# A change to a kernel

A Trainium2 kernel in Tile. Each change is traced through the code before it is run; then its result is given, and at the end why.

## The inputs

From the reference program:

~~~python
D_MODEL = 2048
BATCH = 1
SEQ = 256
DEPTH = 2
D_MIX = D_MODEL
D_SSM = D_MIX // 2
D_ATTN = D_MIX - D_SSM
SSM_GROUP = 16
N_SSM_GROUPS = D_SSM // SSM_GROUP
SSM_STATE = 64
ATTN_HEAD_DIM = 64
ATTN_V_DIM = 2 * ATTN_HEAD_DIM
N_ATTN_HEADS = D_ATTN // ATTN_V_DIM
QK_WIDTH = N_ATTN_HEADS * 2 * ATTN_HEAD_DIM
ROT_DIM = ATTN_HEAD_DIM // 4
ROPE_THETA = 500000.0
Q_BLOCK = 128
DT_MIN = 0.001
DT_MAX = 0.1
LN_EPS = 1e-5
RMS_EPS = 1e-5
DEEPNORM_ALPHA = (2.0 * DEPTH) ** 0.25
DEEPNORM_BETA = (8.0 * DEPTH) ** -0.25
PROJ_SIZES = (D_SSM, D_SSM, QK_WIDTH, QK_WIDTH, D_ATTN, D_ATTN)
D_IN_PROJ = sum(PROJ_SIZES)
PROJ_SPLITS = tuple(int(s) for s in np.cumsum(PROJ_SIZES)[:-1])
kernel_name = "hymba_s5_diffattn_deepnorm_encoder"
~~~

The reference program's inputs, by name, type and shape:

~~~text
x: float32 [1, 256, 2048]
ln_emb_g: float32 [2048]
ln_emb_b: float32 [2048]
w_in: float32 [2, 2048, 6144]
ssm_lam_re: float32 [2, 2, 64, 64]
ssm_lam_im: float32 [2, 2, 64, 64]
ssm_log_step: float32 [2, 2, 64]
ssm_b_re: float32 [2, 2, 64, 64, 16]
ssm_b_im: float32 [2, 2, 64, 64, 16]
ssm_c_re: float32 [2, 2, 64, 16, 64]
ssm_c_im: float32 [2, 2, 64, 16, 64]
ssm_d: float32 [2, 1024]
w_glu: float32 [2, 1024, 1024]
b_glu: float32 [2, 1024]
lambda_q1: float32 [2, 64]
lambda_k1: float32 [2, 64]
lambda_q2: float32 [2, 64]
lambda_k2: float32 [2, 64]
attn_norm_g: float32 [2, 128]
w_out: float32 [2, 2048, 2048]
ln_g: float32 [2, 2048]
ln_b: float32 [2, 2048]
~~~

## The kernel

This version passes the check below.

~~~python
import math
from contextlib import ExitStack
import concourse.bass as bass
import concourse.tile as tile
from concourse import mybir
from concourse._compat import with_exitstack
F32 = mybir.dt.float32
F32R = mybir.dt.float32r
AF = mybir.ActivationFunctionType
ALU = mybir.AluOpType
AX = mybir.AxisListType
D = 2048
S = 256
DEPTH = 2
G = 64
NK = 64
NH = 8
KT = 4
EPS = 1e-5
ALPHA = (2.0 * DEPTH) ** 0.25
TWO_PI = 2.0 * math.pi
MAGIC = 12582912.0
CW1 = 6.28125
CW2 = 1.9350051879882812e-3
CW3 = 3.0199159819567529e-7
C_ID, C_SEL, C_EYE, C_MF, C_MB, C_COS, C_SIN, C_HP, C_W = 0, 128, 192, 208, 209, 210, 466, 722, 723
RAW_BUFS = 4
SPLIT_AHEAD = 2
BUDGET = 1.45
@with_exitstack
def kernel_body(
    ctx: ExitStack,
    tc: tile.TileContext,
    x: bass.AP,
    ln_emb_g: bass.AP,
    ln_emb_b: bass.AP,
    w_in: bass.AP,
    ssm_lam_re: bass.AP,
    ssm_lam_im: bass.AP,
    ssm_log_step: bass.AP,
    ssm_b_re: bass.AP,
    ssm_b_im: bass.AP,
    ssm_c_re: bass.AP,
    ssm_c_im: bass.AP,
    ssm_d: bass.AP,
    w_glu: bass.AP,
    b_glu: bass.AP,
    lambda_q1: bass.AP,
    lambda_k1: bass.AP,
    lambda_q2: bass.AP,
    lambda_k2: bass.AP,
    attn_norm_g: bass.AP,
    w_out: bass.AP,
    ln_g: bass.AP,
    ln_b: bass.AP,
    consts: bass.AP,
    out: bass.AP,
):
    nc = tc.nc
    V, A, PE, GP, SY = nc.vector, nc.scalar, nc.tensor, nc.gpsimd, nc.sync
    mult, add, sub = ALU.mult, ALU.add, ALU.subtract
    sb = ctx.enter_context(tc.tile_pool(name="sb", bufs=1))
    pp = ctx.enter_context(tc.tile_pool(name="pp", bufs=1, space=bass.MemoryType.PSUM))
    def T(shape, tag, bufs=1, dt=F32):
        return sb.tile(shape, dt, tag=tag, name=tag, bufs=bufs)
    def PS(shape, tag, bufs):
        return pp.tile(shape, F32, tag=tag, name=tag, bufs=bufs)
    def tp_bank(shape):
        return PS(shape, "tp", 2)
    def ss_bank(shape):
        return PS(shape, "ss", 2)
    cst = T([128, C_W], "cst")
    SY.dma_start(cst, consts)
    ident = cst[:, C_ID:C_ID + 128]
    sel = cst[:, C_SEL:C_SEL + 64]
    eye = cst[:, C_EYE:C_EYE + 16]
    maskf = cst[:, C_MF:C_MF + 1]
    maskb = cst[:, C_MB:C_MB + 1]
    cos = cst[:, C_COS:C_COS + 256]
    sin = cst[:, C_SIN:C_SIN + 256]
    halfpi = cst[:, C_HP:C_HP + 1]
    mhalf = T([128, 2], "mhalf")
    GP.memset(mhalf, -0.5)
    xv = x[0].rearrange("(k j) d -> j k d", j=4)
    ov = out[0].rearrange("(k j) d -> j k d", j=4)
    xres = tc.dram_tile([S, D], F32, name="xres")
    rpart = tc.dram_tile([S, D], F32, name="rpart")
    u_dr = tc.dram_tile([1024, S], F32, name="u_dr")
    y_dr = tc.dram_tile([1024, S], F32, name="y_dr")
    tab_dr = tc.dram_tile([128, 5, 256], F32, name="tab_dr")
    tabs = {}
    jobs = []
    for l in range(DEPTH):
        for s in range(4):
            jobs += [(l, "in", 0, s), (l, "in", 1, s)]
        order = [2, 3]
        for hp in range(4):
            order += [8 + hp, 12 + hp, 16 + hp]
        order += list(range(20, 24)) + list(range(4, 8))
        for cb in order:
            jobs += [(l, "in", cb, s) for s in range(4)]
        for cb in range(8):
            jobs += [(l, "out", cb, 2), (l, "out", cb, 3)]
        for cb in range(4):
            jobs += [(l, "glu", cb, 0), (l, "glu", cb, 1)]
        for cb in range(8):
            jobs += [(l, "out", cb, 0), (l, "out", cb, 1)]
    raws, split = {}, {}
    def load(i):
        if i >= len(jobs):
            return
        l, kind, cb, s = jobs[i]
        src = {"in": w_in, "glu": w_glu, "out": w_out}[kind][l]
        raw = T([128, KT, 256], "raw", RAW_BUFS)
        SY.dma_start(
            raw,
            src[s * KT * 128:(s + 1) * KT * 128, cb * 256:(cb + 1) * 256].rearrange("(k p) c -> p k c", p=128),
        )
        raws[i] = raw
    def do_split(i):
        if i >= len(jobs):
            return
        raw = raws.pop(i)
        wh = T([128, KT, 256], "wh", SPLIT_AHEAD + 1, F32R)
        wl = T([128, KT, 256], "wl", SPLIT_AHEAD + 1, F32R)
        A.copy(wh, raw)
        V.tensor_tensor(wl, raw, wh.bitcast(F32), sub)
        split[i] = (wh, wl)
    def mm3(o, lh, ll, rh, rl, first, last):
        PE.matmul(o, lhsT=lh, rhs=rh, start=first, stop=False, skip_group_check=True)
        PE.matmul(o, lhsT=lh, rhs=rl, start=False, stop=False, skip_group_check=True)
        PE.matmul(o, lhsT=ll, rhs=rh, start=False, stop=last, skip_group_check=True)
    class Pair:
        def __init__(self):
            self.h = [T([128, 8, 256], f"xh{i}", 1, F32R) for i in range(1)]
            self.l = [T([128, 8, 256], f"xl{i}", 1, F32R) for i in range(1)]
        def more(self):
            self.h.append(T([128, 8, 256], "xh1", 1, F32R))
            self.l.append(T([128, 8, 256], "xl1", 1, F32R))
        def hi(self, kt):
            return self.h[kt // 8][:, kt % 8]
        def lo(self, kt):
            return self.l[kt // 8][:, kt % 8]
    def ln_tiles():
        h = T([128, 16 * 65 * 8], "H")
        r = h[:, 0:4096].rearrange("p (i d) -> p i d", i=2)
        return r, h[:, 4096:6144], h[:, 6144:8192]
    def load_gb(gt, bt, gsrc, bsrc):
        SY.dma_start(gt, gsrc.unsqueeze(0).to_broadcast([128, D]))
        SY.dma_start(bt, bsrc.unsqueeze(0).to_broadcast([128, D]))
    def ln_stats(r, i, c, st):
        V.bn_stats(st[:, i, c, :], r[:, i, c * 512:(c + 1) * 512])
    def ln_finish(r, gt, bt, st, dst):
        ms, rs = [], []
        for i in range(2):
            mv = T([128, 2], "mv", 2)
            V.bn_aggr(mv, st[:, i].rearrange("p c s -> p (c s)"))
            rstd = T([128, 1], "rstd", 2)
            GP.tensor_scalar(rstd, mv[:, 1:2], EPS, None, add)
            GP.tensor_tensor(rstd, rstd, mhalf[:, 0:1], ALU.pow)
            ms.append(mv)
            rs.append(rstd)
        X = None
        if dst is None:
            X = Pair()
            X.more()
        for c in range(4):
            cs = slice(c * 512, (c + 1) * 512)
            for i in range(2):
                V.scalar_tensor_tensor(r[:, i, cs], r[:, i, cs], ms[i][:, 0:1], gt[:, cs], sub, mult)
                V.scalar_tensor_tensor(r[:, i, cs], r[:, i, cs], rs[i], bt[:, cs], mult, add)
            if dst is None:
                SY.dma_start(xres[:, cs].rearrange("(i p) d -> p i d", p=128), r[:, :, cs])
                for k2 in range(2):
                    t = tp_bank([128, 2, 256])
                    for k in range(2):
                        kt = c * 4 + k2 * 2 + k
                        for i in range(2):
                            PE.transpose(t[:, k, i * 128:(i + 1) * 128], r[:, i, kt * 128:(kt + 1) * 128], ident)
                    kt = c * 4 + k2 * 2
                    h, lo_ = X.h[kt // 8][:, kt % 8:kt % 8 + 2], X.l[kt // 8][:, kt % 8:kt % 8 + 2]
                    A.copy(h, t)
                    V.tensor_tensor(lo_, t, h.bitcast(F32), sub)
            else:
                for j in range(4):
                    SY.dma_start(dst[j][:, cs], r[64 * (j % 2):64 * (j % 2) + 64, j // 2, cs])
        return X
    def ssm_tables():
        W = T([128, 14, 128], "a8", 3)
        tab = T([128, 16, 128], "a8", 3)
        lr, li, zr, zi, n, t0, sn, cn, ar, ai, nr, cr, ci, t1 = [W[:, i, :] for i in range(14)]
        ls = T([128, 2], "p_ls")
        for l in range(2):
            ps = slice(64 * l, 64 * l + 64)
            SY.dma_start(lr[ps].rearrange("g (d p) -> g d p", d=2), ssm_lam_re[l].rearrange("d g p -> g d p"))
            SY.dma_start(li[ps].rearrange("g (d p) -> g d p", d=2), ssm_lam_im[l].rearrange("d g p -> g d p"))
            for d in range(2):
                SY.dma_start(ls[ps, d:d + 1], ssm_log_step[l, d].unsqueeze(1))
        step = T([128, 2], "p_st")
        A.activation(step, ls, AF.Exp)
        for d in range(2):
            dsl = slice(64 * d, 64 * d + 64)
            V.tensor_scalar(zr[:, dsl], lr[:, dsl], step[:, d:d + 1], None, mult)
            V.tensor_scalar(zi[:, dsl], li[:, dsl], step[:, d:d + 1], None, mult)
        mag = t1
        A.activation(mag, zr, AF.Exp)
        V.tensor_scalar(n, zi, 1.0 / TWO_PI, MAGIC, mult, add)
        V.tensor_scalar(n, n, MAGIC, None, sub)
        for cw in (CW1, CW2, CW3):
            V.scalar_tensor_tensor(zi, n, -cw, zi, mult, add)
        V.tensor_scalar(zi, zi, 3.1415925, -3.1415925, ALU.min, ALU.max)
        A.activation(sn, zi, AF.Sin)
        A.activation(t0, zi, AF.Abs)
        A.activation(cn, t0, AF.Sin, bias=halfpi, scale=-1.0)
        V.tensor_tensor(ar, mag, cn, mult)
        V.tensor_tensor(ai, mag, sn, mult)
        V.tensor_scalar(nr, ar, 1.0, None, sub)
        den = zr
        V.tensor_tensor(den, lr, lr, mult)
        V.tensor_tensor(t0, li, li, mult)
        V.tensor_tensor(den, den, t0, add)
        V.tensor_tensor(cr, nr, lr, mult)
        V.tensor_tensor(t0, ai, li, mult)
        V.tensor_tensor(cr, cr, t0, add)
        V.tensor_tensor(ci, ai, lr, mult)
        V.tensor_tensor(t0, nr, li, mult)
        V.tensor_tensor(ci, ci, t0, sub)
        V.reciprocal(den, den)
        V.tensor_tensor(tab[:, 0, :], cr, den, mult)
        V.tensor_tensor(tab[:, 4, :], ci, den, mult)
        def cmul(dr, di, pr, pi, qr, qi):
            V.tensor_tensor(dr, pr, qr, mult)
            V.tensor_tensor(t0, pi, qi, mult)
            V.tensor_tensor(dr, dr, t0, sub)
            V.tensor_tensor(di, pr, qi, mult)
            V.tensor_tensor(t0, pi, qr, mult)
            V.tensor_tensor(di, di, t0, add)
        for m in range(1, 4):
            cmul(tab[:, m, :], tab[:, 4 + m, :], tab[:, m - 1, :], tab[:, 3 + m, :], ar, ai)
        V.tensor_copy(tab[:, 8, :], ar)
        V.tensor_copy(tab[:, 12, :], ai)
        for m in range(1, 4):
            cmul(tab[:, 8 + m, :], tab[:, 12 + m, :], tab[:, 7 + m, :], tab[:, 11 + m, :], ar, ai)
        for l in range(2):
            tt = T([128, 5, 256], "tab" if l == 0 else "kx")
            tv = tt[:, 0:4, :].rearrange("p t (g j) -> p t g j", j=4)
            lv = tt[:, 4, :].rearrange("p (v o r g) -> p v o r g", v=2, o=16, r=2)
            ls_ = slice(64 * l, 64 * l + 64)
            for q in range(4):
                t = tp_bank([128, 4, 64])
                for j in range(4):
                    PE.transpose(t[:, j, :], tab[ls_, 4 * q + j, :], ident[ls_, ls_])
                for half in range(2):
                    hs = slice(64 * half, 64 * half + 64)
                    src = t[hs].rearrange("p j g -> p g j")
                    if (half == 0) == (q < 2):
                        src = src[:, :, ::-1]
                    A.copy(tv[hs, q], src)
                if q >= 2:
                    src = t[:, 3, :].rearrange("p (o g) -> p o g", g=4)
                    A.copy(lv[:, q - 2, :, 0, :], src)
                    A.mul(lv[:, q - 2, :, 1, :], src, 1.0 if q == 2 else -1.0)
            if l == 0:
                tabs[0] = tt
            else:
                SY.dma_start(tab_dr, tt)
    cz = [T([128, 2, 8, 32], f"cz{i}") for i in range(2)]
    lt = [T([128, 8, 4, 16], f"lt{i}") for i in range(1)]
    for t in cz + lt:
        GP.memset(t, 0.0)
    class Ssm:
        pass
    ssm = {}
    def ssm_load(l):
        z = ssm[l] = Ssm()
        z.ublocks = 0
        if l == 0:
            z.tab = tabs[0]
        else:
            z.tab = T([128, 5, 256], "tab")
            SY.dma_start(z.tab, tab_dr)
        nat = T([128, 2, 1024], "a8", 3)
        for ri, src in enumerate((ssm_b_re, ssm_b_im)):
            SY.dma_start(nat[64 * ri:64 * ri + 64], src[l].rearrange("d g p c -> g d (p c)"))
        cn = T([128, 2, 8, 128], "a8", 3)
        for ri, src in enumerate((ssm_c_re, ssm_c_im)):
            for d in range(2):
                SY.dma_start(
                    cn[:, ri, :, 64 * d:64 * d + 64],
                    src[l, d].rearrange("(o g) c p -> (g c) o p", o=8),
                )
        z.dd = T([128, 16], "dd")
        GP.memset(z.dd, 0.0)
        for gi in range(4):
            SY.dma_start(
                z.dd[32 * gi:32 * gi + 16, :],
                ssm_d[l].rearrange("(q g c) -> g c q", g=4, c=16)[gi],
            )
        yield 0.0, 2
        z.B = T([128, 2, 64, 16], "bh")
        z.C = T([128, 2, 64, 16], "c8")
        natv = nat.rearrange("q d (p c) -> q (d p) c", c=16)
        Bv = z.B.rearrange("p r g c -> p (r g) c")
        for q in range(4):
            t = tp_bank([128, 4, 128])
            for c in range(4):
                PE.transpose(t[:, c, :], natv[:, :, 4 * q + c], ident)
            A.copy(Bv[:, :, 4 * q:4 * q + 4], t.rearrange("p c g -> p g c"))
            yield 0.0, 1
        Cv = z.C.rearrange("p r (o g) c -> p r o (g c)", o=8)
        for ri in range(2):
            for q in range(2):
                t = tp_bank([128, 4, 128])
                for o in range(4):
                    PE.transpose(t[:, o, :], cn[:, ri, 4 * q + o, :], ident)
                A.mul(Cv[:, ri, 4 * q:4 * q + 4, :], t, 1.0 if ri == 0 else -1.0)
                yield 0.0, 1
    def part(w, z, o, tr, M, m0, m1, op, r):
        gs = slice(8 * o, 8 * o + 8)
        x2 = T([128, 8, 4, 16], "x2")
        for dst, a, m in ((x2, tr + 1, m1), (w[:, r], tr, m0)):
            t = z.tab[:, a, 32 * o:32 * o + 32].rearrange("p (g j) -> p g j", j=4)
            V.tensor_tensor(dst, t.unsqueeze(3).to_broadcast([128, 8, 4, 16]),
                            M[:, m, gs, :].unsqueeze(2).to_broadcast([128, 8, 4, 16]), mult)
        V.tensor_tensor(w[:, r], w[:, r], x2, op)
    def ssm_in(l):
        z = ssm[l]
        z.H = T([128, 16 * 65 * 8], "H").rearrange("p (q k r g) -> p q k r g", q=16, r=2, g=4)
        z.kx = T([128, 16, 7, 16], "kx")
        z.U = T([128, 32, 64], "a8", 3)
        ws = {}
        def wt(o, ri):
            return z.H[:, 2 * o + ri, 0:64].rearrange("p k r g -> p (k r g)").rearrange("p (a b) -> p a b", a=4)
        def trans(o, ri):
            t = tp_bank([128, 4, 128])
            for pr in range(4):
                PE.transpose(t[:, pr, :], ws[o][:, ri, 2 * pr:2 * pr + 2].rearrange("p g j c -> p (g j c)"), ident)
            A.copy(wt(o, ri), t)
        def kernels(o):
            w, c_ = ws[o], cz[o % 2]
            k_ps = tp_bank([128, 2, 64])
            for g in range(8):
                for ri in range(2):
                    gi = g % 4
                    PE.matmul(k_ps[32 * gi:32 * gi + 32, g // 4, :], lhsT=c_[:, ri, g, :],
                              rhs=w[:, ri, g].rearrange("p j c -> p (j c)"),
                              start=ri == 0, stop=ri == 1, tile_position=(0, 32 * gi))
            kx = z.kx[:, 2 * o:2 * o + 2].rearrange("p q m c -> p q (m c)")
            A.activation(kx[:, :, 0:64], k_ps, AF.Copy, scale=maskf)
            A.activation(kx[:, :, 64:112], k_ps[:, :, 16:64], AF.Copy, scale=maskb)
            V.scalar_tensor_tensor(kx[:, :, 48:64], k_ps[:, :, 0:16], maskb, kx[:, :, 48:64], mult, add)
        def states(o):
            ps = []
            for g2 in range(2):
                rows = slice(64 * g2, 64 * g2 + 64)
                s_ = ss_bank([128, 2, 4, 64])
                ps.append(s_)
                for ri in range(2):
                    w = wt(o, ri)
                    for pr in range(4):
                        u = z.U[rows, 4 * o + pr, :]
                        for d in range(2):
                            ds = slice(64 * d, 64 * d + 64)
                            PE.matmul(s_[ds, ri, pr, :], lhsT=w[rows, pr, ds],
                                      rhs=u if d == 0 else u[:, ::-1], start=True, stop=True)
            for g2 in range(2):
                for q in range(2):
                    A.copy(z.H[:, 2 * o + q, 1:65, :, g2::2].rearrange("p k r g -> p r g k"),
                           ps[g2][:, :, 2 * q:2 * q + 2, :])
        done = 0
        for o in range(10):
            if o < 8:
                w = ws[o] = T([128, 2, 8, 4, 16], "w4", 2)
                part(w, z, o, 0, z.B, 0, 1, sub, 0)
                gs = slice(8 * o, 8 * o + 8)
                GP.tensor_copy(cz[o % 2][0:64, :, :, 0:16], z.C[0:64, :, gs, :])
                GP.tensor_copy(cz[o % 2][64:128, :, :, 16:32], z.C[64:128, :, gs, :])
            if 0 < o <= 8:
                trans(o - 1, 1)
                kernels(o - 1)
            yield 1.8, 1
            if o < 8:
                part(ws[o], z, o, 0, z.B, 1, 0, add, 1)
                trans(o, 0)
            while done < o and done < 2 * z.ublocks:
                states(done)
                done += 1
                yield 1.8 if done == 1 else 0.3, 1
            if o == 8:
                kd = z.kx[:, :, 3, :]
                t = T([128, 16, 16], "x2")
                V.tensor_tensor(t, eye.unsqueeze(1).to_broadcast([128, 16, 16]),
                                z.dd.unsqueeze(2).to_broadcast([128, 16, 16]), mult)
                V.tensor_tensor(kd, kd, t, add)
            yield 1.8, 1
        while done < 8:
            if done < 2 * z.ublocks:
                states(done)
                done += 1
            yield 0.1, 1
        GP.memset(z.H[:, :, 0], 0.0)
    def ssm_scan(l):
        z = ssm[l]
        lam = z.tab[:, 4, :].rearrange("p (v q e) -> p v q e", v=2, q=16)
        for s in range(1, 64):
            h = z.H[:, :, s].rearrange("p q r g -> p q (r g)")
            nx = z.H[:, :, s + 1]
            a = T([128, 2, 16, 2, 4], "sa", 2)
            V.tensor_tensor(a.rearrange("p v q r g -> p v q (r g)"), lam,
                            h.unsqueeze(1).to_broadcast([128, 2, 16, 8]), mult)
            V.tensor_tensor(a[:, 0], a[:, 0], nx, add)
            V.tensor_tensor(nx, a[:, 0], a[:, 1, :, ::-1, :], add)
            yield 0.72, 0
    def ssm_out(l):
        z = ssm[l]
        y4s = {}
        hcs = T([128, 2, 2, 2, 4, 64], "bh")
        z.yT = z.yh = None
        selv = sel.rearrange("p (a b c) -> p a b c", a=2, b=2)
        ws = {}
        lps = {}
        def toep(o):
            lp = tp_bank([128, 2, 4, 2, 16])
            for q in range(2):
                kx = z.kx[:, 2 * o + q].rearrange("p m c -> p (m c)")
                for j in range(4):
                    for g2 in range(2):
                        PE.matmul(lp[64 * g2:64 * g2 + 64, q, j], lhsT=kx[:, 16 * (3 - j):16 * (3 - j) + 64],
                                  rhs=selv[:, :, g2, :], start=True, stop=True)
            for q in range(2):
                for g2 in range(2):
                    rows = slice(64 * g2, 64 * g2 + 64)
                    A.copy(lt[0][rows, 4 * q + g2:4 * q + 4:2], lp[rows, q].rearrange("p j g c -> p g j c"))
        def outputs(o):
            yp = ss_bank([128, 4, 64])
            w, hc = ws[o], hcs[:, o % 2]
            for g in range(8):
                dst = yp[64 * (g % 2):64 * (g % 2) + 64, g // 2, :]
                for ri in range(2):
                    PE.matmul(dst, lhsT=w[:, ri, g].rearrange("p j c -> p (j c)"),
                              rhs=hc[:, g // 4, ri, g % 4, :], start=ri == 0, stop=False)
                PE.matmul(dst, lhsT=lt[0][:, g].rearrange("p j c -> p (j c)"),
                          rhs=z.U[:, 4 * o + g // 2, :], start=False, stop=True)
            if o % 2 == 0:
                y4s[o // 2] = T([128, 8, 64], "ub", 2)
            A.copy(y4s[o // 2][:, 4 * (o % 2):4 * (o % 2) + 4, :], yp)
        yv = y_dr.rearrange("(q g c) (j k) -> g j c q k", g=2, c=16, j=4)
        def ready(n):
            for g2 in range(2):
                for j in range(4):
                    SY.dma_start(yv[g2, j][:, 8 * n:8 * n + 8], y4s[n][64 * g2 + 16 * j:64 * g2 + 16 * j + 16])
        def load_y():
            z.yT = T([128, 8, 256], "a8", 3)
            for n in range(2):
                SY.dma_start(z.yT[:, 4 * n:4 * n + 4],
                             y_dr[512 * n:512 * n + 512].rearrange("(o p) t -> p o t", p=128))
        def split_y():
            z.yh = T([128, 8, 256], "bh", 1, F32R)
            z.yl = T([128, 8, 256], "c8", 1, F32R)
            for c in range(4):
                cs = slice(2 * c, 2 * c + 2)
                A.activation(z.yT[:, cs], z.yT[:, cs], AF.Gelu_apprx_tanh)
            for c in range(4):
                cs = slice(2 * c, 2 * c + 2)
                A.copy(z.yh[:, cs], z.yT[:, cs])
                V.tensor_tensor(z.yl[:, cs], z.yT[:, cs], z.yh[:, cs].bitcast(F32), sub)
        for o in range(9):
            if o < 8:
                w = ws[o] = T([128, 2, 8, 4, 16], "w4", 2)
                part(w, z, o, 2, z.C, 0, 1, add, 0)
                for q in range(2):
                    hc = hcs[:, o % 2, q]
                    src = z.H[:, 2 * o + q, 0:64]
                    A.copy(hc[0:64], src[0:64].rearrange("p k r g -> p r g k"))
                    A.copy(hc[64:128], src[64:128, ::-1].rearrange("p k r g -> p r g k"))
            if o > 0:
                outputs(o - 1)
                if o % 2 == 0:
                    ready(o // 2 - 1)
            yield 1.8, 1
            if o < 8:
                part(ws[o], z, o, 2, z.C, 1, 0, sub, 1)
                toep(o)
                yield 1.8, 1
        load_y()
        yield 0.0, 2
        split_y()
        yield 2.0, 0
    swap = list(range(8, 16)) + list(range(0, 8)) + list(range(16, 32))
    def lam_of(l):
        t = T([128, 4, 64], "lv", 1)
        for i, src in enumerate((lambda_q1, lambda_k1, lambda_q2, lambda_k2)):
            SY.dma_start(t[:, i, :], src[l:l + 1, :].to_broadcast([128, 64]))
        tv = t.rearrange("p (m k) d -> p m k d", m=2)
        V.tensor_tensor(tv[:, :, 0, :], tv[:, :, 0, :], tv[:, :, 1, :], mult)
        s2 = T([128, 2], "ls2", 2)
        V.tensor_reduce(s2, tv[:, :, 0, :], AX.X, add)
        e2 = T([128, 2], "le2", 2)
        A.activation(e2, s2, AF.Exp)
        neg = T([128, 1], "nlam", 2)
        init = 0.8 - 0.6 * math.exp(-0.3 * l)
        V.scalar_tensor_tensor(neg, e2[:, 1:2], -init, e2[:, 0:1], add, sub)
        gs = T([128, 1], "gsc", 2)
        SY.dma_start(gs, attn_norm_g[l].unsqueeze(1))
        V.tensor_scalar(gs, gs, 1.0 - init, None, mult)
        return neg, gs
    def rotary(ps, tag, scale, store):
        qs = T([128, 2, 256], "qs")
        A.activation(qs, ps, AF.Copy, scale=scale)
        yield 0.0, 1
        sh = T([128, 2, 256], "sh")
        qr = store[tag] = T([128, 2, 256], tag)
        cb = cos.unsqueeze(1).to_broadcast([128, 2, 256])
        sb_ = sin.unsqueeze(1).to_broadcast([128, 2, 256])
        V.stream_shuffle(sh, qs, swap)
        V.tensor_tensor(qr, qs, cb, mult)
        yield 1.2, 1
        V.tensor_tensor(sh, sh, sb_, mult)
        V.tensor_tensor(qr, qr, sh, add)
        yield 1.2, 0
    def head(hp, h, store, v, oT, neg, gsc):
        if h:
            yield 0.0, 3
        qr, kr = store["qr"], store["kr"]
        sc = PS([128, 2, 2, 256], "sc", 1)
        for m in range(2):
            rows = slice(64 * m, 64 * m + 64)
            for i in range(2):
                PE.matmul(sc[:, m, i, :], lhsT=qr[rows, h, i * 128:(i + 1) * 128], rhs=kr[rows, h, :],
                          start=True, stop=True)
        yield 0.0, 1
        mx = T([128, 4], "mx", 2)
        V.tensor_reduce(mx, sc.rearrange("p m i k -> p (m i) k"), AX.X, ALU.max, negate=True)
        e = T([128, 2, 2, 256], "e4")
        sm = T([128, 4], "sm", 2)
        for m in range(2):
            for i in range(2):
                c = 2 * m + i
                A.activation(e[:, m, i, :], sc[:, m, i, :], AF.Exp, bias=mx[:, c:c + 1], accum_out=sm[:, c:c + 1])
        yield 1.2, 1
        rc = T([128, 4], "rc", 2)
        V.reciprocal(rc, sm)
        V.scalar_tensor_tensor(rc[:, 2:4], sm[:, 0:2], neg, rc[:, 2:4], mult, mult)
        for i in range(2):
            V.scalar_tensor_tensor(e[:, 0, i, :], e[:, 1, i, :], rc[:, 2 + i:3 + i], e[:, 0, i, :], mult, add)
        yield 0.9, 1
        tw = tp_bank([128, 2, 256])
        for i in range(2):
            for k in range(2):
                PE.transpose(tw[:, k, i * 128:(i + 1) * 128], e[:, 0, i, k * 128:(k + 1) * 128], ident)
        wT = T([128, 2, 256], "wT")
        A.copy(wT, tw)
        yield 0.0, 1
        o = ss_bank([128, 2, 128])
        for i in range(2):
            for k in range(2):
                PE.matmul(o[:, i, :], lhsT=wT[:, k, i * 128:(i + 1) * 128], rhs=v[:, k, h * 128:(h + 1) * 128],
                          start=k == 0, stop=k == 1)
        ms = T([128, 2], "ms", 2)
        sq = T([128, 2, 128], "sq")
        for i in range(2):
            A.activation(sq[:, i, :], o[:, i, :], AF.Square, scale=rc[:, i:i + 1], accum_out=ms[:, i:i + 1])
        GP.tensor_scalar(ms, ms, 1.0 / 128.0, EPS, mult, add)
        GP.tensor_tensor(ms, ms, mhalf, ALU.pow)
        GP.tensor_tensor(ms, ms, rc[:, 0:2], mult)
        on = T([128, 2, 128], "on")
        for i in range(2):
            A.activation(on[:, i, :], o[:, i, :], AF.Copy, scale=ms[:, i:i + 1])
        yield 0.0, 1
        t = tp_bank([128, 256])
        for i in range(2):
            PE.transpose(t[:, i * 128:(i + 1) * 128], on[:, i, :], ident)
        A.activation(oT[:, 2 * hp + h, :], t, AF.Copy, scale=gsc)
        yield 0.0, 0
    lanes = []
    clock = [0, 0.0]
    class Lane:
        def __init__(self, gen, prio, after=None):
            self.gen, self.prio, self.at, self.done, self.after = gen, prio, 0, False, after
            lanes.append(self)
            lanes.sort(key=lambda a: a.prio)
        def one(self):
            try:
                cost, gap = next(self.gen)
            except StopIteration:
                self.done = True
                lanes.remove(self)
                return 0.0
            self.at = clock[0] + gap
            return cost
        def ready(self):
            return self.at <= clock[0] and (self.after is None or self.after.done)
    def side(budget):
        clock[0] += 1
        clock[1] = min(clock[1] + budget, budget)
        moved = True
        while moved and clock[1] > 0:
            moved = False
            for a in list(lanes):
                if clock[1] > 0 and a.ready() and not a.done:
                    clock[1] -= a.one()
                    moved = True
                    break
    def finish(lane):
        while not lane.done:
            if lane.after is not None:
                finish(lane.after)
            lane.one()
    r, gt, bt = ln_tiles()
    for j in range(4):
        SY.dma_start(r[64 * (j % 2):64 * (j % 2) + 64, j // 2, :], xv[j])
    load_gb(gt, bt, ln_emb_g, ln_emb_b)
    for i in range(RAW_BUFS):
        load(i)
    st = T([128, 2, 4, 6], "st")
    for i in range(2):
        for c in range(4):
            ln_stats(r, i, c, st)
    for i in range(SPLIT_AHEAD):
        do_split(i)
        load(RAW_BUFS + i)
    X = ln_finish(r, gt, bt, st, None)
    ssm_tables()
    ji = 0
    def step(fn, budget=BUDGET):
        nonlocal ji
        do_split(ji + SPLIT_AHEAD)
        load(ji + SPLIT_AHEAD + RAW_BUFS)
        wh, wl = split.pop(ji)
        fn(wh, wl)
        ji += 1
        side(budget)
    def acc_bank():
        return PS([128, 2, 256], "acc", 2)
    def sub_step(acc, s, hi, lo, k0, k1, tok_major=False, budget=BUDGET):
        def fn(wh, wl):
            for m in range(2):
                ms = slice(m * 128, (m + 1) * 128)
                for k in range(KT):
                    kt = s * KT + k
                    first, last = m == 0 and kt == k0, kt == k1
                    if tok_major:
                        mm3(acc[:, m, :], hi(kt)[:, ms], lo(kt)[:, ms], wh[:, k, :], wl[:, k, :], first, last)
                    else:
                        mm3(acc[:, m, :], wh[:, k, ms], wl[:, k, ms], hi(kt), lo(kt), first, last)
        step(fn, budget)
    def block(hi, lo, n=4, tok_major=False):
        acc = acc_bank()
        for s in range(n):
            sub_step(acc, s, hi, lo, 0, n * KT - 1, tok_major)
        return acc
    l_load = Lane(ssm_load(0), 1)
    for l in range(DEPTH):
        finish(l_load)
        z = ssm[l]
        l_in = Lane(ssm_in(l), 3)
        uview = u_dr.rearrange("(q g c) (j k) -> g j c q k", g=2, c=16, j=4)
        l_in.one()
        def u_done(b, acc):
            ub = T([128, 2, 256], "ub", 2)
            A.copy(ub, acc)
            SY.dma_start(u_dr[256 * b:256 * b + 256].rearrange("(o p) t -> p o t", p=128), ub)
            for g2 in range(2):
                for j in range(4):
                    SY.dma_start(z.U[64 * g2 + 16 * j:64 * g2 + 16 * j + 16, 8 * b:8 * b + 8],
                                 uview[g2, j][:, 8 * b:8 * b + 8])
            z.ublocks = b + 1
        hi, lo = X.hi, X.lo
        acc2 = [acc_bank(), acc_bank()]
        for s in range(4):
            for b in range(2):
                sub_step(acc2[b], s, hi, lo, 0, 15)
                if s == 3:
                    u_done(b, acc2[b])
        for b in (2, 3):
            u_done(b, block(hi, lo))
        neg, gsc = lam_of(l)
        l_scan = Lane(ssm_scan(l), 5, after=l_in)
        oT = T([128, 8, 256], "a8", 3)
        store = {}
        heads = []
        for hp in range(4):
            acc = block(hi, lo)
            for a in heads:
                finish(a)
            rq = Lane(rotary(acc, "qr", 0.125, store), 0)
            rq.one()
            acc = block(hi, lo)
            finish(rq)
            rk = Lane(rotary(acc, "kr", 1.0, store), 0)
            rk.one()
            acc = block(hi, lo, tok_major=True)
            v = T([128, 2, 256], "v", 2)
            A.copy(v, acc)
            finish(rk)
            if hp == 0:
                l_out = Lane(ssm_out(l), 4, after=l_scan)
            heads = [Lane(head(hp, h, store, v, oT, neg, gsc), 1 + 0.1 * h) for h in range(2)]
        for b in range(4):
            acc = block(hi, lo)
            if b == 3:
                for a in heads:
                    finish(a)
            sg = T([128, 2, 256], "qs" if b == 3 else "sh")
            A.activation(sg, acc, AF.Silu)
            V.tensor_tensor(oT[:, 2 * b:2 * b + 2, :], oT[:, 2 * b:2 * b + 2, :], sg, mult)
        sgs = T([128, 8, 256], "a8", 3)
        for b in range(4):
            acc = block(hi, lo)
            A.activation(sgs[:, 2 * b:2 * b + 2, :], acc, AF.Silu)
        M = Pair()
        for c in range(4):
            cs = slice(2 * c, 2 * c + 2)
            A.copy(M.h[0][:, cs], oT[:, cs])
            V.tensor_tensor(M.l[0][:, cs], oT[:, cs], M.h[0][:, cs].bitcast(F32), sub)
        for cb in range(8):
            cs = slice(cb * 256, (cb + 1) * 256)
            xr = T([128, 2, 256], "xr", 2)
            SY.dma_start(xr, xres[:, cs].rearrange("(i p) d -> p i d", p=128))
            acc = acc_bank()
            for s in (0, 1):
                sub_step(acc, s, M.hi, M.lo, 0, 7, tok_major=True)
            V.scalar_tensor_tensor(xr, xr, ALPHA, acc, mult, add)
            SY.dma_start(rpart[:, cs].rearrange("(i p) d -> p i d", p=128), xr)
        finish(l_out)
        V.tensor_tensor(sgs, sgs, z.yT, mult)
        bg = T([128, 8], "bg", 2)
        SY.dma_start(bg, b_glu[l].rearrange("(o p) -> p o", p=128))
        M.more()
        for b in range(4):
            acc = block(lambda k: z.yh[:, k], lambda k: z.yl[:, k], 2)
            for m in range(2):
                o = 2 * b + m
                sg = T([128, 256], "sq")
                A.activation(sg, acc[:, m, :], AF.Sigmoid, bias=bg[:, o:o + 1])
                V.tensor_tensor(sg, sg, sgs[:, o, :], mult)
                A.copy(M.h[1][:, o, :], sg)
                V.tensor_tensor(M.l[1][:, o, :], sg, M.h[1][:, o, :].bitcast(F32), sub)
        r, gt, bt = ln_tiles()
        load_gb(gt, bt, ln_g[l], ln_b[l])
        st = T([128, 2, 4, 6], "st")
        if l + 1 < DEPTH:
            l_load = Lane(ssm_load(l + 1), 1)
        for cb in range(8):
            cs = slice(cb * 256, (cb + 1) * 256)
            xr = T([128, 2, 256], "xr", 2)
            SY.dma_start(xr, rpart[:, cs].rearrange("(i p) d -> p i d", p=128))
            acc = acc_bank()
            for s in (2, 3):
                sub_step(acc, s, M.hi, M.lo, 8, 15, tok_major=True)
            V.tensor_tensor(r[:, :, cs], xr, acc, add)
            if cb % 2:
                for i in range(2):
                    ln_stats(r, i, cb // 2, st)
        X = ln_finish(r, gt, bt, st, None if l + 1 < DEPTH else ov)
def _constants():
    import numpy as np
    f32 = np.float32
    c = np.zeros((128, C_W), f32)
    c[:, C_ID:C_ID + 128] = np.eye(128)
    for g in range(4):
        for d in range(2):
            for i in range(16):
                p = 32 * g + 16 * d + i
                c[p, C_SEL + 16 * g + i] = 1
                if d == 0:
                    c[p, C_EYE + i] = 1
                    c[p, C_MF] = 1
                else:
                    c[p, C_MB] = 1
    inv = f32(500000.0) ** (-np.arange(0, 16, 2, dtype=f32) / f32(16))
    t = np.arange(256)
    pos = (4 * (t % 64) + t // 64).astype(f32)
    ang = (inv.astype(f32)[:, None] * pos[None, :]).astype(f32)
    c[:, C_COS:C_COS + 256] = 1
    for m in range(2):
        c[64 * m:64 * m + 8, C_COS:C_COS + 256] = np.cos(ang)
        c[64 * m + 8:64 * m + 16, C_COS:C_COS + 256] = np.cos(ang)
        c[64 * m:64 * m + 8, C_SIN:C_SIN + 256] = -np.sin(ang)
        c[64 * m + 8:64 * m + 16, C_SIN:C_SIN + 256] = np.sin(ang)
    c[:, C_HP] = math.pi / 2
    return c
_INS = ['x', 'ln_emb_g', 'ln_emb_b', 'w_in', 'ssm_lam_re', 'ssm_lam_im', 'ssm_log_step',
        'ssm_b_re', 'ssm_b_im', 'ssm_c_re', 'ssm_c_im', 'ssm_d', 'w_glu', 'b_glu',
        'lambda_q1', 'lambda_k1', 'lambda_q2', 'lambda_k2', 'attn_norm_g', 'w_out', 'ln_g', 'ln_b']
_OUTS = [((1, S, D), 'float32')]
def kernel(**inputs):
    import numpy as _np
    import concourse.bacc as _bacc
    import concourse.tile as _tile
    from concourse import mybir as _mybir
    from concourse.bass_utils import run_bass_kernel_spmd as _run
    nc = _bacc.Bacc("TRN2", target_bir_lowering=False, num_devices=1)
    arrays, args = {}, []
    for name in _INS + ['consts']:
        a = _constants() if name == 'consts' else _np.ascontiguousarray(inputs[name])
        arrays[f"in_{name}_dram"] = a
        args.append(nc.dram_tensor(f"in_{name}_dram", a.shape, _mybir.dt.from_np(a.dtype), kind="ExternalInput").ap())
    for i, (shape, dtype) in enumerate(_OUTS):
        dt = _mybir.dt.from_np(_np.dtype(dtype))
        args.append(nc.dram_tensor(f"out_{i}_dram", shape, dt, kind="ExternalOutput").ap())
    with _tile.TileContext(nc) as tc:
        kernel_body(tc, *args)
    r = _run(nc, [arrays], core_ids=[0])
    got = tuple(r.results[0][f"out_{i}_dram"] for i in range(len(_OUTS)))
    return got[0]
~~~

## The check

Each version is built for the chip and then run in the instruction-level simulator with its race detector on. The run must end, and the outputs must be finite and agree with the reference within bounds. A version can fail by a data race, a semaphore race, a deadlock, NaN or inf, wrong values, a read of memory that it has not written, or a refusal by the build. The simulator fills memory that was never written with NaN and refuses most reads of bytes that still belong to an earlier tile. Tile gives a tile its slot at its first write; tiles of one tag take their slots in the order in which the code first writes them, while other ready work may be reordered; a deadlock over slots is found when the kernel is built. The race detector takes semaphore waits and drains, with what follows from them, as order. Queue order serves between TensorE's matmuls and transposes, except in the row-tile case below; on another engine it does not order a compute instruction's write after an earlier compute instruction's read, whatever the distance. It also counts as data races, when nothing orders them, two engines on one PSUM bank and 32-partition quadrant, reads included; two matmuls from different row tiles of one tiling mode into one bank and quadrant; and two Pool instructions in which different Q7 cores both read or both write the same 16 partitions, the cores being counted from each operand's start partition. A wait on an engine's compute instruction covers its earlier compute instructions. Most reads of SBUF or PSUM bytes last written under another tensor's name are refused, padding included.

## Change 1, to the kernel above

~~~diff
--- before.py
+++ after.py
@@ -57,6 +57,7 @@
     out: bass.AP,
 ):
     nc = tc.nc
+    ctx.enter_context(tc.manual_schedule())
     V, A, PE, GP, SY = nc.vector, nc.scalar, nc.tensor, nc.gpsimd, nc.sync
     mult, add, sub = ALU.mult, ALU.add, ALU.subtract
     sb = ctx.enter_context(tc.tile_pool(name="sb", bufs=1))
@@ -150,7 +151,7 @@
         SY.dma_start(bt, bsrc.unsqueeze(0).to_broadcast([128, D]))
     def ln_stats(r, i, c, st):
         V.bn_stats(st[:, i, c, :], r[:, i, c * 512:(c + 1) * 512])
-    def ln_finish(r, gt, bt, st, dst):
+    def ln_finish(r, gt, bt, st, dst, box):
         ms, rs = [], []
         for i in range(2):
             mv = T([128, 2], "mv", 2)
@@ -162,7 +163,7 @@
             rs.append(rstd)
         X = None
         if dst is None:
-            X = Pair()
+            X = box[0] = Pair()
             X.more()
         for c in range(4):
             cs = slice(c * 512, (c + 1) * 512)
@@ -181,12 +182,12 @@
                     h, lo_ = X.h[kt // 8][:, kt % 8:kt % 8 + 2], X.l[kt // 8][:, kt % 8:kt % 8 + 2]
                     A.copy(h, t)
                     V.tensor_tensor(lo_, t, h.bitcast(F32), sub)
+                yield c
             else:
                 for j in range(4):
                     SY.dma_start(dst[j][:, cs], r[64 * (j % 2):64 * (j % 2) + 64, j // 2, cs])
-        return X
     def ssm_tables():
-        W = T([128, 14, 128], "a8", 3)
+        W = T([128, 14, 128], "kx")
         tab = T([128, 16, 128], "a8", 3)
         lr, li, zr, zi, n, t0, sn, cn, ar, ai, nr, cr, ci, t1 = [W[:, i, :] for i in range(14)]
         ls = T([128, 2], "p_ls")
@@ -204,6 +205,7 @@
             V.tensor_scalar(zi[:, dsl], li[:, dsl], step[:, d:d + 1], None, mult)
         mag = t1
         A.activation(mag, zr, AF.Exp)
+        yield 1.0, 1
         V.tensor_scalar(n, zi, 1.0 / TWO_PI, MAGIC, mult, add)
         V.tensor_scalar(n, n, MAGIC, None, sub)
         for cw in (CW1, CW2, CW3):
@@ -212,6 +214,7 @@
         A.activation(sn, zi, AF.Sin)
         A.activation(t0, zi, AF.Abs)
         A.activation(cn, t0, AF.Sin, bias=halfpi, scale=-1.0)
+        yield 1.0, 1
         V.tensor_tensor(ar, mag, cn, mult)
         V.tensor_tensor(ai, mag, sn, mult)
         V.tensor_scalar(nr, ar, 1.0, None, sub)
@@ -225,6 +228,7 @@
         V.tensor_tensor(ci, ai, lr, mult)
         V.tensor_tensor(t0, nr, li, mult)
         V.tensor_tensor(ci, ci, t0, sub)
+        yield 2.0, 1
         V.reciprocal(den, den)
         V.tensor_tensor(tab[:, 0, :], cr, den, mult)
         V.tensor_tensor(tab[:, 4, :], ci, den, mult)
@@ -237,14 +241,21 @@
             V.tensor_tensor(di, di, t0, add)
         for m in range(1, 4):
             cmul(tab[:, m, :], tab[:, 4 + m, :], tab[:, m - 1, :], tab[:, 3 + m, :], ar, ai)
+            yield 1.2, 1
         V.tensor_copy(tab[:, 8, :], ar)
         V.tensor_copy(tab[:, 12, :], ai)
         for m in range(1, 4):
             cmul(tab[:, 8 + m, :], tab[:, 12 + m, :], tab[:, 7 + m, :], tab[:, 11 + m, :], ar, ai)
+            yield 1.2, 1
         for l in range(2):
-            tt = T([128, 5, 256], "tab" if l == 0 else "kx")
-            tv = tt[:, 0:4, :].rearrange("p t (g j) -> p t g j", j=4)
-            lv = tt[:, 4, :].rearrange("p (v o r g) -> p v o r g", v=2, o=16, r=2)
+            if l == 0:
+                tt = T([128, 5, 256], "tab")
+                rows = [tt[:, q, :] for q in range(5)]
+            else:
+                tt = [T([128, 2, 256], "v", 2) for _ in range(2)] + [T([128, 1, 256], "sq")]
+                rows = [tt[q // 2][:, q % 2, :] for q in range(5)]
+            tv = [rows[q].rearrange("p (g j) -> p g j", j=4) for q in range(4)]
+            lv = rows[4].rearrange("p (v o r g) -> p v o r g", v=2, o=16, r=2)
             ls_ = slice(64 * l, 64 * l + 64)
             for q in range(4):
                 t = tp_bank([128, 4, 64])
@@ -255,15 +266,17 @@
                     src = t[hs].rearrange("p j g -> p g j")
                     if (half == 0) == (q < 2):
                         src = src[:, :, ::-1]
-                    A.copy(tv[hs, q], src)
+                    A.copy(tv[q][hs], src)
                 if q >= 2:
                     src = t[:, 3, :].rearrange("p (o g) -> p o g", g=4)
                     A.copy(lv[:, q - 2, :, 0, :], src)
                     A.mul(lv[:, q - 2, :, 1, :], src, 1.0 if q == 2 else -1.0)
+                yield 0.0, 1
             if l == 0:
                 tabs[0] = tt
             else:
-                SY.dma_start(tab_dr, tt)
+                for q in range(3):
+                    SY.dma_start(tab_dr[:, 2 * q:min(2 * q + 2, 5)], tt[q])
     cz = [T([128, 2, 8, 32], f"cz{i}") for i in range(2)]
     lt = [T([128, 8, 4, 16], f"lt{i}") for i in range(1)]
     for t in cz + lt:
@@ -274,11 +287,9 @@
     def ssm_load(l):
         z = ssm[l] = Ssm()
         z.ublocks = 0
-        if l == 0:
-            z.tab = tabs[0]
-        else:
-            z.tab = T([128, 5, 256], "tab")
-            SY.dma_start(z.tab, tab_dr)
+        if l:
+            tabs[l] = T([128, 5, 256], "tab")
+            SY.dma_start(tabs[l], tab_dr)
         nat = T([128, 2, 1024], "a8", 3)
         for ri, src in enumerate((ssm_b_re, ssm_b_im)):
             SY.dma_start(nat[64 * ri:64 * ri + 64], src[l].rearrange("d g p c -> g d (p c)"))
@@ -325,9 +336,9 @@
         V.tensor_tensor(w[:, r], w[:, r], x2, op)
     def ssm_in(l):
         z = ssm[l]
+        z.tab = tabs[l]
         z.H = T([128, 16 * 65 * 8], "H").rearrange("p (q k r g) -> p q k r g", q=16, r=2, g=4)
         z.kx = T([128, 16, 7, 16], "kx")
-        z.U = T([128, 32, 64], "a8", 3)
         ws = {}
         def wt(o, ri):
             return z.H[:, 2 * o + ri, 0:64].rearrange("p k r g -> p (k r g)").rearrange("p (a b) -> p a b", a=4)
@@ -589,15 +600,18 @@
             self.at = clock[0] + gap
             return cost
         def ready(self):
-            return self.at <= clock[0] and (self.after is None or self.after.done)
+            return not self.done and self.at <= clock[0] and (self.after is None or self.after.done)
     def side(budget):
         clock[0] += 1
         clock[1] = min(clock[1] + budget, budget)
+        for a in list(lanes):
+            if a.prio < 2 and a.ready():
+                clock[1] -= a.one()
         moved = True
         while moved and clock[1] > 0:
             moved = False
             for a in list(lanes):
-                if clock[1] > 0 and a.ready() and not a.done:
+                if a.prio >= 2 and a.ready():
                     clock[1] -= a.one()
                     moved = True
                     break
@@ -619,8 +633,8 @@
     for i in range(SPLIT_AHEAD):
         do_split(i)
         load(RAW_BUFS + i)
-    X = ln_finish(r, gt, bt, st, None)
-    ssm_tables()
+    box = {}
+    ln = ln_finish(r, gt, bt, st, None, box)
     ji = 0
     def step(fn, budget=BUDGET):
         nonlocal ji
@@ -649,13 +663,19 @@
         for s in range(n):
             sub_step(acc, s, hi, lo, 0, n * KT - 1, tok_major)
         return acc
-    l_load = Lane(ssm_load(0), 1)
     for l in range(DEPTH):
-        finish(l_load)
+        next(ln)
+        X = box[0]
+        if l == 0:
+            l_load = Lane(ssm_load(0), 1)
+            l_load.one()
+            l_tab = Lane(ssm_tables(), 1)
+        else:
+            finish(l_load)
         z = ssm[l]
-        l_in = Lane(ssm_in(l), 3)
+        z.U = T([128, 32, 64], "a8", 3)
+        l_in = Lane(ssm_in(l), 3, after=l_tab)
         uview = u_dr.rearrange("(q g c) (j k) -> g j c q k", g=2, c=16, j=4)
-        l_in.one()
         def u_done(b, acc):
             ub = T([128, 2, 256], "ub", 2)
             A.copy(ub, acc)
@@ -672,6 +692,7 @@
                 sub_step(acc2[b], s, hi, lo, 0, 15)
                 if s == 3:
                     u_done(b, acc2[b])
+            next(ln, None)
         for b in (2, 3):
             u_done(b, block(hi, lo))
         neg, gsc = lam_of(l)
@@ -752,7 +773,9 @@
             if cb % 2:
                 for i in range(2):
                     ln_stats(r, i, cb // 2, st)
-        X = ln_finish(r, gt, bt, st, None if l + 1 < DEPTH else ov)
+        ln = ln_finish(r, gt, bt, st, None if l + 1 < DEPTH else ov, box)
+    for _ in ln:
+        pass
 def _constants():
     import numpy as np
     f32 = np.float32
~~~

### Trace

1. Hunks in order.
   - `tc.manual_schedule()` is entered for the whole body.
   - `ln_finish` becomes a generator. It stores its `Pair` in `box[0]` and yields after each 512-column chunk; with a `dst` it never yields.
   - `ssm_tables` becomes a generator. `W` moves from tag `a8` to `kx`. The layer-1 table moves from one `kx` tile to two `v` tiles and one `sq` tile, stored by three DMAs to `tab_dr`.
   - `ssm_load` sets `tabs[1]`; `ssm_in` reads `z.tab = tabs[l]`. `z.U` is made in the layer loop.
   - `side` runs every ready lane of priority below 2 once, then the others against the budget.
   - The layer loop does `next(ln)`, then one `next(ln, None)` per `s`. `l_in` gets `after=l_tab`, and its early `l_in.one()` goes.
   - The last `ln` is drained at the end.

2. Sizes. `W` is 14·128 = 1792 floats; `z.kx` is 16·7·16 = 1792. `v` tiles are [128,2,256] as before. `sq` is 256 floats in each use. `tab` stays 2048 floats on `a8`. No tag grows. The DMA slices are `[0:2]`, `[2:4]`, `[4:5]` against tiles of 2, 2 and 1 rows; `rows[4]` is `tt[2][:, 0]`. Shapes agree.

3. Is each X chunk traced before its matmuls? `sub_step(s)` reads `hi(kt)` for kt = 4s..4s+3. `next(ln)` at the top produces c=0, kt 0..3. After s=0 comes c=1, after s=1 c=2, after s=2 c=3 (kt 12..15). After s=3 the generator ends and the default absorbs it. Blocks 2 and 3 find all 16. The order holds.

4. Layer 0 lane times. `l_load.one()` loads `nat` and `cn`, with `at` = 2. At clock 1, `l_tab` takes its first leg. `l_load` does its four B transposes at clocks 2..5 and its four C transposes at 6..9. `l_tab` has 3 + 3 + 3 + 4 + 4 = 17 yields with gap 1, so it ends at clock 18.

5. Does `a8` (3 slots) jam? First writes: `nat`, `cn`, `tab` (clock 4), then `z.U` in `u_done(0)` after step 7. `nat` has its last read at clock 5, so `z.U` inherits that slot. Next is `oT`, written by the heads, long after `cn` ends at clock 9 and `tab` at about 17. No jam here.

6. Are `v`, `sq` and `kx` free in time? The first head `v` is written after step 28 (8 + 8 + 12), past clock 18. `z.kx` is written only inside `ssm_in`, which `after=l_tab` keeps until `W` is finished. `sq` is next used in a head. All three follow their predecessors in the trace.

7. Does `ssm_in(0)` find its inputs? The body starts at its first `next`, after `l_tab.done`, so `tabs[0]` exists; `z.B` and `z.C` were traced by clock 9. For layer 1, `tabs[1]` is set in `ssm_load(1)`, and `finish(l_load)` runs before `l_in` exists. The `tab_dr` writes precede that read in the trace.

8. Tag `H`, one slot. `ln_tiles` puts r, gt and bt in `T([128, 16 * 65 * 8], "H")`, and `ssm_in` takes another tile of that tag for `z.H`. The old code traced all of `ln_finish` before `ssm_in`. Now the two can interleave; is `z.H` first written before r's last use?
   - Layer 0: `l_in` waits for `l_tab`, clock 18. `ln` ends after step 8. Safe.
   - Layer 1: `l_tab.done` has been true since layer 0, so `after` holds nothing back.

9. Layer 1 by hand. `next(ln)` traces only c=0. `finish(l_load)` runs. `l_in` is created with `at` 0 and is ready at once. The earlier scan and output lanes are finished, and only `l_load`, at cost 0, ran during the last `out` steps, so `clock[1]` sits at its cap of 1.45.
   - Step 1 (s=0, b=0): `side` runs `l_in`: `part(w, z, o, 0, z.B, 0, 1, sub, 0)` and the `cz` copies, then `yield 1.8, 1`. The budget is 1.45 − 1.8 = −0.35.
   - Step 2 (s=0, b=1): the budget is 1.10, above zero, and `at` is met. `l_in` runs `part(..., add, 1)` and `trans(0, 0)`, whose `A.copy(wt(o, ri), t)` writes `z.H[:, 0, 0:64]`. This is the first write of the new `H` tile.
   - Only then does `next(ln, None)` trace c=1, which reads and writes r and reads gt and bt, all in the old `H` tile. Chunks 2 and 3 come after s=1 and s=2.
   The first write of `z.H` is therefore traced ahead of three quarters of r's accesses, with one slot for both.

10. Could the engines slip past this? The ACT copy into `z.H` needs the slot, which is released only after all of r's accessors. In written order, the ACT queue has that copy ahead of the `A.copy(h, t)` of c=1..3. Tag `tp` has two slots. The `trans(0, 0)` tile occupies one until the blocked copy reads it. For c=1, k2=0 takes the other slot, and its release needs an `A.copy(h, t)` behind the blocked copy. The k2=1 transposes, which read r, then get no bank. r is never released: the copy waits for r, and r waits for work behind the copy. The split's `A.copy(wh, raw)` for later jobs is also stuck behind it.

11. What does `manual_schedule` do? Its definition is not printed. The name and the hand-placed lanes indicate that the traced order is kept. A scheduler free to delay the `z.H` copy might let the c=1 work pass and rotate the second `tp` slot, but entering this mode points the other way.

12. Remaining places. The last `ln` with `dst=ov` has no yield, and `for _ in ln` runs it whole. `ready` with `not self.done` protects the copied lane list. Layer 0's tail calls `ln_tiles` after `finish(l_out)`, so `z.H` is done by then. PE operands, tile positions and PSUM shapes are unchanged.

13. Weighing. Shapes, slots and the layer 0 order close. The one fault is at layer 1: `after=l_tab` holds back `z.H` only at layer 0, and at layer 1 step 2 writes `z.H` while r still has three chunks to go in the single `H` slot. In traced order that should be a cycle over slots found at the build, on every run. The remaining doubt is the unprinted scheduling mode. The forecast is a deadlock.

Verdict before the run: it deadlocks (chance of passing: 10 in 100).

### Result

The version deadlocked.

~~~text
DeadlockException: Deadlock detected!
Tile H_6742 (needed by I-6790, InstTensorCopy from kernel.py::349) is waiting for a slot of tag 'H' (without tag= or offset=, a tile's tag is its name) of pool 'sb' (bufs=1); all of that tag's slots are held by H_6086.
Tile tp_6803 (needed by I-6804, InstMatmult from kernel.py::180) is waiting for a slot of tag 'tp' (without tag= or offset=, a tile's tag is its name) of pool 'pp' (bufs=2); all of that tag's slots are held by tp_6785, tp_6796.
Tile raw_6814 (needed by I-6815, InstDMACopy from kernel.py::116) is waiting for a slot of tag 'raw' (without tag= or offset=, a tile's tag is its name) of pool 'sb' (bufs=4); all of that tag's slots are held by raw_6617, raw_6647, raw_6716, raw_6755.
If the tiles on a line above must be live at the same time, raise bufs= for their tag or give some of them another tag.
  line 825, in kernel: with _tile.TileContext(nc) as tc:
~~~

## Trying a fix

Steps 9 and 10 found it: `H_6742` is layer 1's `z.H`, whose `trans(0, 0)` copy waits on `H_6086`, the old `r`. Transpose I-6804 then lacks a `tp` bank. `ssm_in(1)` must start only after the last `r` access.

~~~diff
--- before.py
+++ after.py
@@ -675,5 +675,4 @@
         z = ssm[l]
         z.U = T([128, 32, 64], "a8", 3)
-        l_in = Lane(ssm_in(l), 3, after=l_tab)
         uview = u_dr.rearrange("(q g c) (j k) -> g j c q k", g=2, c=16, j=4)
         def u_done(b, acc):
@@ -694,4 +693,5 @@
                     u_done(b, acc2[b])
             next(ln, None)
+        l_in = Lane(ssm_in(l), 3, after=l_tab)
         for b in (2, 3):
             u_done(b, block(hi, lo))
~~~

All four `ln` chunks are now traced before the lane exists, so every access to the old `H` tile precedes the first write of `z.H`. Layer 0 still waits for `l_tab`. `u_done` needs only `z.U`, and `l_scan` is created later. No tag grows. Layer 1's later lane shifts its legs against the heads, but `U`, `oT`, `sgs` and `yT` still follow released `a8` tiles. A hidden race or value fault past the build is the remaining risk. Chance of passing: 86 in 100.

The patched version passed the check.

The run confirms that creating `l_in` after the `s` loop cures the deadlock in the simulator check; the patched version was not run on a chip. "must start only after the last `r` access" is too strong: the first leg of `ssm_in` writes no `H` bytes, so just its first `z.H` write has to follow. Layer 1 gives up overlap with eight steps, the last two needlessly, since chunk 3 is traced after `s == 2`.

## Why change 1 failed

The rule is the check's: a tile gets its slot at its first write, and with one `H` slot that write waits for the release of the holder. A copy placed in written order ahead of work that must release the holder closes a cycle if that work cannot get past it. Here `A.copy(h, t)` of chunk 1 stayed behind the blocked copy on the ACT queue, both `tp` slots stayed held, and the next transposes that read r had no bank. Before the change `ln_finish` was traced whole before `ssm_in`, so every access to r preceded the first write of `z.H`.

On a chip. The build stops while the instructions are being ordered, so no program exists and nothing reaches a chip.

The trace in hindsight. The forecast was right, by the true cause. Steps 8 to 10 decided it. The message reports no budgets, but its numbering agrees with the two legs at 1.45 and 1.10. One phrase in step 9 is false: "three quarters of r's accesses". Eight adds and eight `bn_stats` were already traced. Each chunk has 4 vector operations, 1 DMA and 8 transposes, so 39 of 68 accesses remained; three of the four `ln_finish` chunks is the true statement. Step 11 rested on the unprinted `manual_schedule`. The result settles that doubt for this build: the blocked copy was not moved behind chunk 1's work. The patched version passed, so the check found no second fault in it.

To carry over. When a routine becomes a generator interleaved with lanes, check for each tag, in every layer, that when a new tile is first written a slot is unused or its holder's last access has been traced. If not, check whether the accesses that remain can run while that write waits: if they depend on work held behind it, the build deadlocks. An `after=` gate on a lane that finished in an earlier layer holds nothing back.
